# A change to a kernel

A Trainium2 kernel in raw Bass. Each change is traced through the code before it is run; then its result is given, and at the end why.

## The inputs

From the reference program:

~~~python
D_MODEL = 2048
BATCH = 1
SEQ = 512
DEPTH = 1
DEC_BATCH = 8
DEC_SEQ = 4
PAST_LEN = 4096
PAGE_SIZE = 128
HEAD_DIM = 64
ATT_WIDTH = D_MODEL // 4
ATT_HEADS = ATT_WIDTH // HEAD_DIM
ATT_KV_HEADS = ATT_HEADS // 4
ATT_GROUP = ATT_HEADS // ATT_KV_HEADS
ATT_KV_WIDTH = ATT_KV_HEADS * HEAD_DIM
WINDOW = 128
N_BUCKETS = 32
MAX_DISTANCE = 128
POOL_WIDTH = D_MODEL // 4
POOL_WINDOWS = (2, 4, 8, 16)
POOL_GROUPS = len(POOL_WINDOWS)
POOL_GROUP_DIM = POOL_WIDTH // POOL_GROUPS
POOL_BUF = max(POOL_WINDOWS) - 1
GLA_HEADS = 4
GLA_VALUE_WIDTH = D_MODEL // 2
GLA_KEY_WIDTH = GLA_VALUE_WIDTH // 2
GLA_DK = GLA_KEY_WIDTH // GLA_HEADS
GLA_DV = GLA_VALUE_WIDTH // GLA_HEADS
GLA_GATE_RANK = 16
GLA_GATE_TAU = 16.0
GLA_CHUNK = 32
MIX_WIDTH = ATT_WIDTH + POOL_WIDTH + GLA_VALUE_WIDTH
IN_SPLITS = (ATT_WIDTH, ATT_KV_WIDTH, ATT_KV_WIDTH, POOL_WIDTH,
             GLA_KEY_WIDTH, GLA_KEY_WIDTH, GLA_VALUE_WIDTH, GLA_VALUE_WIDTH)
N_MOD = 6
EPS = 1e-6
def setup_inputs(seed: int = 0) -> dict:
    key = jax.random.key(seed)
    ks = jax.random.split(key, 24)
    f32 = jnp.float32
    def nrm(k, shape, s=1.0):
        return jax.random.normal(k, shape, f32) * s
    lb = min(WINDOW, PAST_LEN)
    return {
        'x_prompt': nrm(ks[0], (BATCH, SEQ, D_MODEL)),
        'x_sample': nrm(ks[1], (DEC_BATCH, DEC_SEQ, D_MODEL)),
        'cache_win_k': nrm(ks[2], (DEPTH, DEC_BATCH, lb, ATT_KV_HEADS, HEAD_DIM)),
        'cache_win_v': nrm(ks[3], (DEPTH, DEC_BATCH, lb, ATT_KV_HEADS, HEAD_DIM)),
        'state_pool': nrm(ks[4], (DEPTH, DEC_BATCH, POOL_BUF, POOL_WIDTH)),
        'state_gla': nrm(ks[5], (DEPTH, DEC_BATCH, GLA_HEADS, GLA_DK, GLA_DV), 4.0),
        'c_prompt': nrm(ks[6], (BATCH, D_MODEL)),
        'c_sample': nrm(ks[7], (DEC_BATCH, D_MODEL)),
        'w_ada': nrm(ks[8], (DEPTH, D_MODEL, N_MOD * D_MODEL), 0.5 * D_MODEL ** -0.5),
        'b_ada': nrm(ks[9], (DEPTH, N_MOD * D_MODEL), 0.02),
        'g_mix': 1.0 + nrm(ks[10], (DEPTH, D_MODEL), 0.05),
        'g_ffn': 1.0 + nrm(ks[11], (DEPTH, D_MODEL), 0.05),
        'w_in': nrm(ks[12], (DEPTH, D_MODEL, IN_WIDTH), D_MODEL ** -0.5),
        'w_out': nrm(ks[13], (DEPTH, MIX_WIDTH, D_MODEL), MIX_WIDTH ** -0.5),
        'rel_bias': nrm(ks[14], (N_BUCKETS, ATT_HEADS), 0.5),
        'sinks': nrm(ks[15], (DEPTH, ATT_HEADS)),
        'w_pool': nrm(ks[16], (DEPTH, POOL_GROUPS, POOL_GROUP_DIM, POOL_GROUP_DIM), POOL_GROUP_DIM ** -0.5),
        'pool_scale': 1.0 + nrm(ks[17], (DEPTH, POOL_WIDTH), 0.1),
        'w_a2': nrm(ks[18], (DEPTH, GLA_GATE_RANK, GLA_KEY_WIDTH), GLA_GATE_RANK ** -0.5),
        'b_a2': nrm(ks[19], (DEPTH, GLA_KEY_WIDTH), 0.1),
        'g_gla': 1.0 + nrm(ks[20], (DEPTH, GLA_VALUE_WIDTH), 0.05),
        'w_gu': nrm(ks[21], (DEPTH, D_MODEL, 2 * D_FF), D_MODEL ** -0.5),
        'w_down': nrm(ks[22], (DEPTH, D_FF, D_MODEL), D_FF ** -0.5),
        'g_final': 1.0 + nrm(ks[23], (D_MODEL,), 0.05),
    }
def setup_inputs(seed=0):
    import zlib
    import numpy as np
    out = dict(_drawn_inputs(seed))
    spreads = {}
    factors = {'g_ffn': 4.081, 'rel_bias': 4.451, 'sinks': 23.727, 'pool_scale': 4.315, 'g_gla': 8.0}
    for name, (base, spread) in spreads.items():
        noise = np.random.default_rng([zlib.crc32(name.encode()), seed]).standard_normal(out[name].shape)
        drawn = base * np.exp(spread * noise) if base else spread * noise
        out[name] = __import__('jax').numpy.asarray(drawn.astype(out[name].dtype))
    for name, factor in factors.items():
        out[name] = (out[name] * factor).astype(out[name].dtype)
    return out
~~~

## The kernel

This version passes the check below. Parts that the changes do not touch are left out, as marked.

~~~python
from contextlib import ExitStack
import numpy as np
import concourse.bass as bass
from concourse import mybir
F32 = mybir.dt.float32
F32R = mybir.dt.float32r
I32 = mybir.dt.int32
ALU = mybir.AluOpType
ACT = mybir.ActivationFunctionType
AX_X = mybir.AxisListType.X
P = 128
D = 2048
KT = D // P
SEQ, DEC_B, DEC_T = 512, 8, 4
HPT, HST = SEQ // 2, DEC_B * DEC_T // 2
HT = HPT + HST
NT = 2 * HT
WIN, HD, KVH, GRP = 128, 64, 2, 4
NB = SEQ // WIN
BUF = 15
GH, DK, DV = 4, 128, 256
RANK = 16
CH = 32
# ... lines 24 to 32 left out
NSEQ = 1 + DEC_B * DEC_T
# ... lines 34 to 47 left out
LEAD = 3
# ... lines 49 to 71 left out
def scol(b):
    return HPT + b * DEC_T
# ... lines 74 to 96 left out
    out, at = {}, 0
# ... lines 98 to 101 left out
PRM, PRM_N = offsets([("g_mix", KT), ("g_ffn", KT), ("g_final", KT), ("b_ada", 96),
                      ("sinks", 8), ("sinks_dec", 4), ("c", KT * 9)])
CST, CST_N = offsets([("ident", P), ("sel", NSEQ), ("chunk_reset", NT), ("chunk_mask", P), ("dec_mask", 32),
                      ("dec_rows", DEC_B), ("dec_cols", DEC_B * 32), ("pool_inv", 64), ("ones", P), ("eps", 1)])
HP_AT, HP_N = offsets([("w_pool", P), ("w_a2", P), ("b_a2", 1), ("g_gla", 2), ("pool_scale", 1)])
MSK, MSK_N = offsets([("keep", 256), ("neg", 256), ("keep_dec", 320), ("neg_dec", 320)])
class At:
# ... lines 109 to 114 left out
    def div(self, m, scale=1, plus=0):
        return self.base // m * scale + plus
    def mod(self, m):
        return self.base % m
# ... lines 119 to 127 left out
def slots(s):
    lo, up = chunks(s)
# ... lines 130 to 134 left out
KEPT = 2 * NFC - 2
# ... lines 136 to 158 left out
def program(nc, ctx, ins, outs):
# ... lines 160 to 162 left out
    def sb(name, shape, dt=F32, at=None):
        n = int(np.prod(shape[1:])) * 4
        if at is None:
            at = spot[0]
            spot[0] = (at + n + 31) // 32 * 32
        return nc.alloc_sbuf_tensor_at(name, shape, dt, offset=at)
# ... lines 169 to 172 left out
    mod_at = spot[0]
    MOD = sb("MOD", [P, 4 * KT, NSEQ])
    CS = sb("CS", [P, KT, CP])
# ... lines 176 to 181 stand in the diff
    HH = sb("HH", [P, KT, NT], F32R)
    HL = sb("HL", [P, KT, NT], F32R)
    mix_at = spot[0]
# ... lines 185 to 193 left out
    KTT = sb("KTT", [P, NT])
    VTT = sb("VTT", [P, NT])
    VTK = sb("VTK", [P, NB + 1, P])
# ... lines 197 to 207 left out
    KC = sb("KC", [P, DEC_B, WIN])
    VC = sb("VC", [P, DEC_B, P])
# ... lines 210 to 213 left out
    PT = [sb(f"PT{i}", [P, 4, P]) for i in range(2)]
    LS = sb("LS", [P, KVH, 2, 160])
    PTN = sb("PTN", [32, 4, P])
    QS = sb("QS", [P, DEC_B, 32])
# ... lines 218 to 222 left out
    STD = sb("STD", [P, 32])
# ... lines 224 to 228 left out
    GQ = sb("GQ", [P, NT])
    GK = sb("GK", [P, NT])
    KDT = sb("KDT", [P, NB + 1, P])
    spot[0] = d_at
    v_at = spot[0]
    GV = [sb(f"GV{i}", [P, NT]) for i in range(2)]
    GG = [sb(f"GG{i}", [P, NT], at=v_at + i * tile_b) for i in range(2)]
    GVT = sb("GVT", [P, NB + 1, DV])
    gb_at = spot[0]
    GB = sb("GB", [P, NT])
    GT = sb("GT", [P, NT])
    OT = sb("OT", [P, NB, DV], at=gb_at)
    EB = sb("EB", [P, NT])
# ... lines 242 to 257 stand in the diff
    X1 = sb("X1", [P, KT, NT], at=x1_at)
    assert max(attn_end, gla_end, end0) <= nc.sbuf_usable_end, (attn_end, gla_end, end0, nc.sbuf_usable_end)
    half_b = HT * 4
# ... lines 261 to 297 left out
    PJ = ctx.enter_context(nc.psum_tensor("PJ", [P, 4, 512], F32))
    PS = ctx.enter_context(nc.psum_tensor("PS", [P, 4, 512], F32))
# ... lines 300 to 302 left out
    def cst(name):
        a, b = CST[name]
        return CN[:, a:b]
    ident, ones = cst("ident"), cst("ones")
    eps = cst("eps")
    def halves(ap):
        return ap.rearrange("p (a n) -> p a n", a=2)
    def pair(ap, stride, n):
        return bass.AP(ap.tensor, ap.offset, [ap.ap[0], [stride, 2], [1, n]], runtime_checks=ap.runtime_checks,
                       dep_tracking_offset=ap.dep_tracking_offset)
    def prompt(ap):
        return pair(ap, HPT + 2 * HST, HPT)
    def decode(ap):
        return ap[:, HPT:HPT + 2 * HST]
    def bank_prompt(ps):
        return pair(ps, 512 + HST, HPT)
    def o_block(b):
# ... lines 320 to 325 stand in the diff
        "small_in x_in cs_zero csil neg_sinks "
        "hi lo used "
        "ada_used ada_rows ada_t mod_done mod_scaled "
        "xsq acc sum_done rms rstd nrm nrm_aff nrm_dec h_hi h_lo "
        "masks_in cache_in bias_kept bias_done qs_zero up_zero kv_out v_t v_tok "
        "dec_q_packed dec_scores dec_logits dec_max dec_shift dec_exp dec_sink_exp dec_recip dec_probs dec_turned "
# ... lines 332 to 345 left out
    S = {n: ctx.enter_context(nc.semaphore(n)) for n in names}
# ... lines 347 to 384 left out
    def _(sp):
        lo, up = PRM["c"]
        sp.dma_start(CIN[:, :], ins["params"][:, lo:up]).then_inc(S["small_in"], 16)
        sp.dma_start(PR[:, :], ins["params"][:, 0:lo]).then_inc(S["small_in"], 16)
        sp.dma_start(CN[:, :], ins["consts"]).then_inc(S["small_in"], 16)
        lo, up = CST["sel"]
        for a in (0, 64):
            sp.dma_start(SEL[a:a + 64, :], ins["consts"][0:64, lo:up]).then_inc(S["small_in"], 16)
# ... lines 393 to 396 left out
        def load_ada(n):
# ... lines 398 to 405 left out
            for w in range(2):
                sp.dma_start(AR[n % AS][:, 2 * HB * w:2 * HB * w + 2 * HB].rearrange("p (k n) -> p k n", k=2),
                             ins["weights"][r + w].rearrange("p (k n) -> p k n", k=2)[:, :, c:c + HB]).then_inc(at, 16)
# ... lines 409 to 411 left out
        for n in range(ADA_V * A_FIRST):
            if n == AS:
                sp.dma_start(MIX[:, :, :], ins["xT"]).then_inc(S["x_in"], 16)
# ... lines 415 to 426 left out
        def load_group(s):
# ... lines 428 to 435 left out
            for j, r in enumerate(rows_of(s)):
                sp.dma_start(GR[s % 2][:, j, :], ins["weights"][r]).then_inc(group_in[s % 2], 16)
# ... lines 438 to 456 left out
    def _(g):
        g.memset(CS[:, :, :], 0.0).then_inc(S["cs_zero"], 1)
        g.wait_ge(S["xsq"], 2)
        g.tensor_tensor(AC0[:, :], QX0[0][:, :], QX0[1][:, :], ALU.add).then_inc(S["acc"], 1)
        for k in range(2, KT):
            g.wait_ge(S["xsq"], k + 1)
            g.wait_ge(S["acc"], k - 1)
            g.tensor_tensor(AC0[:, :], AC0[:, :], QX0[k % 4][:, :], ALU.add).then_inc(S["acc"], 1)
        for k in range(KT):
# ... lines 466 to 470 left out
            g.tensor_tensor(td, decode(MIX[:, k, :]), MOD[:, KT + k, 1:NSEQ], ALU.mult).then_inc(S["nrm_dec"], 1)
            g.wait_ge(S["nrm_dec"], 2 * k + 1)
            g.tensor_tensor(td, td, MOD[:, k, 1:NSEQ], ALU.add).then_inc(S["nrm_dec"], 1)
        g.wait_ge(S["h_lo"], KT)
# ... lines 475 to 487 stand in the diff
        for kv in range(KVH):
            g.tensor_tensor(SBT[:, kv], SBT[:, kv], mask("keep_dec").rearrange("p (g n) -> p g n", g=2), ALU.mult)\
                .then_inc(S["bias_kept"], 1)
        g.tensor_tensor(BT[:, :, :], BT[:, :, :], mask("keep").unsqueeze(1).broadcast_to([P, 8, 256]), ALU.mult)\
            .then_inc(S["bias_kept"], 1)
        g.wait_ge(S["bias_kept"], 3)
        for kv in range(KVH):
# ... lines 495 to 499 left out
        g.dma_start(HP[:, :], ins["head_params"][0]).then_inc(S["head_in"], 16)
        g.memset(ATT[:, :, :], 0.0).then_inc(S["gla_zero"], 1)
        g.memset(ATD[:, :], 0.0).then_inc(S["gla_zero"], 1)
        for m in (At(M_W["k"]), At(M_W["v"])):
            g.wait_ge(freed[m.mod(2)], left(m))
        for n, t in enumerate((KTT, VTT)):
            g.dma_start(outs["kv_prompt"][n], t[:, pcol(NB - 1):pcol(NB - 1) + WIN]).then_inc(S["kv_out"], 16)
            g.dma_start(outs["kv_dec"][n], decode(t[:, :])).then_inc(S["kv_out"], 16)
        g.wait_ge(S["cache_in"], 96)
        g.dma_start(outs["k_past"], KC[:, :, DEC_T:WIN]).then_inc(S["kv_out"], 16)
        g.dma_start(outs["v_past"], VC[DEC_T:WIN, :, :]).then_inc(S["kv_out"], 16)
        step = 0
        for q in range(4):
            m = At(M_U + q)
            g.wait_ge(freed[m.mod(2)], left(m))
            cur, cur_e = UP, UE[:, q]
            for i in range(q + 1):
# ... lines 517 to 521 left out
                g.tensor_tensor(WE[i % 2][:, :, lo - 1:], cur_e[:, :, lo - 1:],
                                cur_e[:, :, lo - 1 - n:BUF + DEC_T - n], ALU.add).then_inc(S["u_step"], 1)
# ... lines 524 to 526 left out
            lo, up = CST["pool_inv"]
# ... lines 528 to 544 left out
        for q in range(4):
            g.dma_start(outs["pool_dec"][:, q], UE[:, q, :, DEC_T:]).then_inc(S["ue_out"], 16)
        g.dma_start(outs["pool_prompt"], UO[:, :, :]).then_inc(S["ue_out"], 16)
        g.wait_ge(S["att_stored"], NB)
        g.wait_ge(S["kv_out"], 16 * 6)
        g.wait_ge(S["ue_out"], 80)
        g.memset(VR[:, :, :], 0.0).then_inc(S["gla_zero"], 1)
# ... lines 552 to 591 left out
        def load_x1(n):
            lo, up = X1_BACK[n:n + 2]
# ... lines 594 to 619 left out
    def _(a):
# ... lines 621 to 630 left out
        def rows(step, pair):
# ... lines 632 to 672 left out
        for n, name in enumerate(W_TILES[2:]):
            m, v = At(M_W[name]), At(T_W[name])
            hi(v + LEAD)
            if name == "q0":
# ... lines 677 to 680 left out
                a.activation(VTK[0:32, NB, :], PS[0:32, 1, 0:P], ACT.Copy).then_inc(S["v_tok"], 1)
            if name != "ga":
                rows(A_FIRST + n, (m + 1).mod(2))
            else:
                a.wait_ge(S["dec_shift"], 1)
                for i in range(4):
                    a.activation(LS[:, i // 2, i % 2], LS[:, i // 2, i % 2], ACT.Exp, bias=STD[:, i:i + 1],
                                 accum_out=STD[:, 8 + i:9 + i]).then_inc(S["dec_exp"], 1)
# ... lines 689 to 708 left out
        for q in range(4):
            k0 = 1 if q == 0 else 0
            for n in range(4):
# ... lines 712 to 714 left out
                for j in range(2):
                    a.activation(LG[n][:, j, 128 * k0:], LG[n][:, j, 128 * k0:], ACT.Exp, bias=st[:, j:j + 1],
                                 accum_out=st[:, 4 + j:5 + j]).then_inc(S["att_exp"], 1)
# ... lines 718 to 735 left out
            a.activation(UE[:, q, 4:8, BUF:], PJ[:, 2 * m.mod(2) + 1, 0:HST].rearrange("p (b t) -> p b t", t=DEC_T),
                         ACT.Copy).then_inc(freed[m.mod(2)], 1)
            m, v = m + 1, v + 2
        def at(h, name):
            x = HEAD_TILES.index(name)
            return At(M_HEAD + 6 * h + x), At(T_HEAD + 12 * h + 2 * x)
        for h in range(GH):
            def head_rows(name):
                rows(hb_in_head(h, name), (at(h, name)[0] + 1).mod(2))
            def by_token(e):
                a.wait_ge(S["gv_turned"], 4 * h + 2 * e + 1)
# ... lines 747 to 753 stand in the diff
            hi(v + (1 + LEAD))
            a.wait_ge(S["att_stored"], NB)
            a.wait_ge(S["kv_out"], 16 * 6)
            evacuate(m, v + 1, GQ[:, :])
            m, v = at(h, "gk")
            hi(v + LEAD)
# ... lines 760 to 762 left out
            a.activation(halves(MIX[:, 4 + h, :]), PS[:, 2:4, 0:HT], ACT.Identity,
                         scale=HP[:, HP_AT["pool_scale"][0]:HP_AT["pool_scale"][1]]).then_inc(S["pool_done"], 1)
            a.wait_ge(S["gate_abs"], h + 1)
            a.activation(GT[:, :], GT[:, :], ACT.Exp, scale=-1.0).then_inc(S["gate_exp"], 1)
            a.wait_ge(S["gate_exp"], h + 1)
            a.activation(GT[:, :], GT[:, :], ACT.Ln, bias=ones[:, 0:1]).then_inc(S["gate_ln"], 1)
            hi(v + (1 + LEAD))
            a.wait_ge(S["gate_sums"], h + 1)
            a.activation(EB[:, :], GT[:, :], ACT.Exp, scale=1.0 / TAU).then_inc(S["exp_b"], 1)
            a.activation(EN[:, :], GT[:, :], ACT.Exp, scale=-1.0 / TAU).then_inc(S["exp_minus_b"], 1)
            a.wait_ge(S["to_last"], 2 * h + 2)
            a.activation(ED[:, :], ED[:, :], ACT.Exp, scale=1.0 / TAU).then_inc(S["exp_to_last"], 1)
            evacuate(m, v + 1, GK[:, :])
            m, v = at(h, "gv0")
            hi(v + LEAD)
            a.wait_ge(S["k_turned"], 2 * h + 1)
# ... lines 779 to 785 stand in the diff
            m, v = at(h, "gv1")
            hi(v + LEAD)
            by_token(0)
            head_rows("gv1")
            hi(v + (1 + LEAD))
            evacuate(m, v + 1, GV[1][:, :])
            m, v = at(h, "gg0")
            hi(v + LEAD)
            by_token(1)
            head_rows("gg0")
            hi(v + (1 + LEAD))
            evacuate(m, v + 1, GG[0][:, :], ACT.Silu)
            m, v = at(h, "gg1")
            hi(v + LEAD)
            a.wait_ge(S["out_mm"], h + 1)
            a.wait_ge(S["gla_zero"], 3)
# ... lines 802 to 819 stand in the diff
            a.activation(HH[:, k, :], MIX[:, k, :], ACT.Copy).then_inc(S["h_hi"], 1)
        def square_x1(k):
            a.wait_ge(S["x1_done"], X1_STEPS + 32 * 2 + 2 * k + 2)
            a.wait_ge(S["x1_acc"], X1_SUMS + k + 1)
            a.activation(QXF[:, :], X1[:, k, :], ACT.Square).then_inc(S["x1_sq"], 1)
        def keep_x1(k, x1, square, out):
            a.activation(square, x1, ACT.Square).then_inc(S["x1_sq"], 1)
# ... lines 827 to 842 left out
        def hi_op(n):
            raw_ready(a, n)
            a.wait_ge(S["w_used"], n - 2) if n >= 3 else a.wait_ge(S["p_used"], 8 + (5, 7, 8)[n])
            a.activation(split_part(n, 0), operand(n), ACT.Copy).then_inc(S["w_hi"], 1)
        def slot(s, i):
            if i == 1:
# ... lines 849 to 853 left out
                a.activation(W1[:, :], (PS, PJ)[s % 2][:, 0, 0:HT], ACT.Copy).then_inc(S["copied"], 1)
            elif i == 2:
                a.wait_ge(S["w_used"], nth(s, 2))
                a.wait_ge(S["taken"], 2 * s - 1 if s > PLAIN else 2)
                a.activation(W5[:, :], (PS, PJ)[s % 2][:, 1, 0:HT], ACT.Copy).then_inc(S["copied"], 1)
            elif i == 3 and s < FT:
                a.wait_ge(S["w_used"], nth(s, 3))
                a.wait_ge(S["taken"], 2 * s)
                a.activation(SG[0][:, :], (PS, PJ)[s % 2][:, 0, 0:HT], ACT.Silu).then_inc(S["c11_read"], 1)
# ... lines 863 to 867 left out
        def parts_hi(p, n):
            x, up = AF[p % 2], AF[3 if p > KEPT else 2]
            at = KT // 2 - 2 + p % 2
            if n == 0:
                a.wait_ge(S["taken"], 2 * (4 * (p // 2) + p % 2 + 3))
                if p >= KEPT:
                    a.wait_ge(S["w_used"], nth(FT))
                    a.activation(HS[:, HS_AT[0], 0, at, :], x[:, 0:HT], ACT.Copy).then_inc(S["af_hi"], 1)
# ... lines 876 to 878 left out
                a.activation(SQ[:, 0, 0, :], x[:, 0:HT], ACT.Copy).then_inc(S["af_hi"], 1)
            elif n == 1:
                out = HS[:, HS_AT[1]:HS_AT[1] + 2, 0, at, :] if p >= KEPT else SQ[:, 0, 1:3, :]
                a.activation(out, halves(up[:, :]), ACT.Copy).then_inc(S["af_hi"], 1)
# ... lines 883 to 981 left out
    def _(d):
        def lo(v, n=HU):
            d.wait_ge(S["hi"], v.val(1))
            d.tensor_tensor(WL[v.mod(RAW)][:, 0:n], RW[v.mod(RAW)][:, 0:n], WH[v.mod(HIS)][:, 0:n].bitcast(F32),
                            ALU.subtract).then_inc(S["lo"], 1)
# ... lines 987 to 995 left out
        def scale_by(step, gain, first, n, k):
            d.wait_ge(S["mod_done"], step + 1)
            mod = MOD[:, first:first + n, :]
# ... lines 999 to 1085 left out
        def normalise(job, k0):
# ... lines 1087 to 1089 left out
            d.tensor_tensor(st[:, 10:12], st[:, 4:6], st[:, 6:8], ALU.add).then_inc(S["att_recip"], 1)
# ... lines 1091 to 1097 left out
        for q in range(4):
            k0 = 1 if q == 0 else 0
            for n in range(4):
                job, kv, pair = 4 * q + n, n % 2, n // 2
# ... lines 1102 to 1106 left out
                d.scalar_tensor_tensor(out=lg, in0=PS[:, n % 2, :].rearrange("p (j k) -> p j k", j=2)[:, :, 128 * k0:],
                                       scalar=HD ** -0.5, in1=BT[:, head:head + 2, 128 * k0:],
                                       op0=ALU.mult, op1=ALU.add).then_inc(S["att_logits"], 1)
# ... lines 1110 to 1127 left out
        def at(h, name):
            x = HEAD_TILES.index(name)
            return At(M_HEAD + 6 * h + x), At(T_HEAD + 12 * h + 2 * x)
        def mix_head(h):
            d.wait_ge(S["out_turned"], h + 1)
            for e in range(2):
                tile = MIX[:, 8 + 2 * h + e, :]
                g = HP_AT["g_gla"][0] + e
                gain = HP[:, g:g + 1]
                m = at(h, f"gg{e}")[0]
# ... lines 1138 to 1145 stand in the diff
                mod_part(hb_in_head(h, name), (at(h, name)[0] + 1).mod(2))
            def update(c):
                last = pcol(c, CH) + CH - 1
                d.wait_ge(S["chunk_mm"], NCH * h + c + 1)
                if c == 0:
                    d.wait_ge(S["head_in"], 16 * (h + 1))
                    d.tensor_copy(SS[1][:, :], chunk_up(c)).then_inc(S["state_up"], 1)
# ... lines 1153 to 1166 left out
            d.tensor_scalar(halves(GB[:, :]), PS[:, 0:2, 0:HT], HP[:, HP_AT["b_a2"][0]:HP_AT["b_a2"][1]], None,
                            ALU.add).then_inc(S["gate_x"], 1)
# ... lines 1169 to 1183 left out
            d.tensor_tensor(decode(ED[:, :]).rearrange("p (s t) -> p s t", t=DEC_T),
                            b[:, :, DEC_T - 1:DEC_T].broadcast_to([P, DEC_B, DEC_T]), b, ALU.subtract)\
                .then_inc(S["to_last"], 1)
            d.wait_ge(S["exp_b"], h + 1)
            m = at(h, "gq")[0]
            d.wait_ge(freed[m.mod(2)], left(m))
            d.scalar_tensor_tensor(out=GQ[:, :], in0=GQ[:, :], scalar=DK ** -0.5, in1=EB[:, :], op0=ALU.mult,
# ... lines 1191 to 1198 stand in the diff
            m = at(h, "gk")[0]
            d.wait_ge(S["exp_to_last"], h + 1)
            d.wait_ge(freed[m.mod(2)], left(m))
            d.tensor_tensor(ED[:, :], ED[:, :], GK[:, :], ALU.mult).then_inc(S["k_to_last"], 1)
            d.wait_ge(S["k_to_last"], h + 1)
            d.wait_ge(S["exp_minus_b"], h + 1)
            d.tensor_tensor(GK[:, :], GK[:, :], EN[:, :], ALU.mult).then_inc(S["k_decayed"], 1)
            lo(v + LEAD)
            lo(v + (1 + LEAD))
# ... lines 1208 to 1220 stand in the diff
            lo(v + LEAD)
            lo(v + (1 + LEAD))
            head_mod("gv1")
            v = at(h, "gg0")[1]
            lo(v + LEAD)
            for c in range(12):
                if c == 4:
                    lo(v + (1 + LEAD))
                if c == 8:
                    head_mod("gg0")
                update(c)
            v = at(h, "gg1")[1]
# ... lines 1233 to 1254 stand in the diff
                mix_head(GH - 1)
            d.wait_ge(S["h_hi"], KT + k + 1)
            d.tensor_tensor(HL[:, k, :], MIX[:, k, :], HH[:, k, :].bitcast(F32), ALU.subtract)\
                .then_inc(S["h_lo"], 1)
        def residual(m, k):
# ... lines 1260 to 1265 left out
            d.scalar_tensor_tensor(out=prompt(tile), in0=bank_prompt(banks(m)), scalar=MOD[:, gate, 0:1],
                                   in1=prompt(tile), op0=ALU.mult, op1=ALU.add).then_inc(freed[m.mod(2)], 1)
            d.wait_ge(S["x1_tmp"], k + 1)
            d.tensor_tensor(decode(tile), decode(tile), SC[:, :], ALU.add).then_inc(S["x1_done"], 1)
# ... lines 1270 to 1283 left out
        def half_residual(k, w):
# ... lines 1285 to 1297 left out
            d.tensor_tensor(x[:, dec], x[:, dec], SC[:, 0:HST], ALU.add).then_inc(S["x1_done"], 1)
# ... lines 1299 to 1302 left out
        def combine(s, n):
            a11, a21, a12, a22 = (weight_part(s, x) for x in ((0, 1, 2, 3) if s < FT else (0, 2, 1, 3)))
            if n == 0:
                d.wait_ge(group_in[s % 2], groups_in(s))
                d.tensor_tensor(a21, a21, a22, ALU.add).then_inc(S["combined"], 1)
# ... lines 1308 to 1318 left out
        def add_part(src, dst, out):
            d.tensor_tensor(out[:, :], dst[:, :], src, ALU.add).then_inc(S["sums"], 1)
# ... lines 1321 to 1387 left out
        def turn_parts(p, n):
            b11, b12 = (AF[p % 2][:, HT * a:HT * a + HT] for a in range(2))
            up, at = AF[3 if p > KEPT else 2], KT // 2 - 2 + p % 2
# ... lines 1391 to 1505 left out
    def _(e):
# ... lines 1507 to 1565 left out
        def project(m, v, side=None, halves_done=0):
            e.wait_ge(freed[m.mod(2)], left(m, 0))
# ... lines 1568 to 1575 left out
        def project_two(m, v, ready, halves_done, side=None):
            for t in range(2):
                if m.base + t >= 2:
                    e.wait_ge(freed[(m + t).mod(2)], left(m + t, 0))
# ... lines 1580 to 1599 left out
        def v_by_token():
            e.wait_ge(freed[M_W["v"] % 2], left(At(M_W["v"])))
            e.wait_ge(S["rms"], 1)
            for b in range(NB):
                mm = e.transpose(PS[:, 0, WIN * b:WIN * b + WIN], VTT[:, pcol(b):pcol(b) + WIN], ident)
            mm.then_inc(S["v_t"], 1)
            e.transpose(PS[0:32, 1, 0:P], decode(VTT[:, :]), ident).then_inc(S["v_t"], 1)
        def dec_scores():
# ... lines 1608 to 1620 stand in the diff
                mm = e.transpose(PS[:, 2, P * n:P * n + P], LS[:, n // 2, n % 2, 0:WIN], ident)
            mm.then_inc(S["dec_turned"], 1)
            for n in range(4):
                mm = e.transpose(PS[0:32, 3, P * n:P * n + P], LS[:, n // 2, n % 2, WIN:160], ident)
# ... lines 1625 to 1637 stand in the diff
        for n, name in enumerate(W_TILES[2:]):
            m, side = At(M_W[name]), jobs.get(name, {})
            if name != "ga":
# ... lines 1641 to 1643 left out
        def scores(q, pair):
# ... lines 1645 to 1649 left out
            for j in range(2):
                for kb in range(1 if q == 0 else 0, 2):
                    keys, at = pcol(q - 1 + kb), 256 * j + WIN * kb
                    for kv in range(KVH):
                        rows = slice(HD * kv, HD * kv + HD)
# ... lines 1655 to 1668 left out
        def values(q, pair):
# ... lines 1670 to 1673 left out
            for j in range(2):
                for kb in range(k0, 2):
                    for kv in range(KVH):
                        rows = slice(HD * kv, HD * kv + HD)
# ... lines 1678 to 1690 left out
        def at(h, name):
            x = HEAD_TILES.index(name)
            return At(M_HEAD + 6 * h + x), At(T_HEAD + 12 * h + 2 * x)
        def o_turn(h):
            e.wait_ge(S["out_scaled_a"], 3 * (h + 1))
            e.wait_ge(S["out_scaled_d"], 2 * h + 2)
            e.wait_ge(S["seq_up"], DEC_B * (h + 1))
# ... lines 1698 to 1705 stand in the diff
                if h:
                    e.wait_ge(S["mixed"], 2 * h)
                lo, up = HP_AT["w_a2"]
                for w in range(2):
                    mm = e.matmul(PS[:, w, 0:HT], HP[0:RANK, lo:up], GA[0:RANK, HT * w:HT * w + HT],
                                  start=True, stop=True)
                mm.then_inc(S["gate_mm"], 1)
            def pool_group():
                e.wait_ge(S["att_stored"], NB)
                e.wait_ge(S["u_step"], sum(U_STEPS[:h + 1]))
                lo, up = HP_AT["w_pool"]
                for w in range(2):
                    mm = e.matmul(PS[:, 2 + w, 0:HT], HP[:, lo:up], MIX[:, 4 + h, HT * w:HT * w + HT],
                                  start=True, stop=True)
                mm.then_inc(S["pool_mm"], 1)
            def k_by_token():
                e.wait_ge(S["k_to_last"], h + 1)
# ... lines 1723 to 1729 stand in the diff
                e.wait_ge(S["pool_done"], h + 1)
                for b in range(NB):
                    mm = e.matmul(PS[:, 2, P * b:P * b + P], GK[:, pcol(b):pcol(b) + P], GQ[:, pcol(b):pcol(b) + P],
                                  start=True, stop=True)
                mm.then_inc(S["a_mm"], 1)
                e.matmul(PS[0:32, 3, 0:32], decode(GK[:, :]), decode(GQ[:, :]), start=True, stop=True)\
                    .then_inc(S["a_mm"], 1)
            def v_turn(x):
                m = at(h, f"gv{x}")[0]
                e.wait_ge(freed[m.mod(2)], left(m))
                if x == 0:
                    e.wait_ge(S["k_by_token"], 2 * h + 2)
                else:
                    e.wait_ge(S["gv_by_token"], 4 * h + 2)
# ... lines 1744 to 1750 stand in the diff
                    e.wait_ge(S["gv_by_token"], 4 * h + 4)
                    e.wait_ge(S["a_masked"], 2 * h + 2)
                else:
                    e.wait_ge(S["state_up"], NCH * h + 2 * n)
                for c in (2 * n, 2 * n + 1):
                    rows = slice(CH * (c % 4), CH * (c % 4) + CH)
# ... lines 1757 to 1760 left out
            def block_out(b):
                e.wait_ge(S["state_up"], NCH * h + 4 * b + 3)
                for j in range(4):
                    c, rows = 4 * b + j, slice(CH * j, CH * j + CH)
                    if c:
                        at = pcol(c, CH)
                        mm = e.matmul(o_block(b)[rows, :], GQ[:, at:at + CH], SS[c % STATES][:, :],
# ... lines 1768 to 1791 stand in the diff
                project(m, v, joined(*sides, ada_beside(m, b, k_half, k_turn)), b)
            beside("gq", 6, 11, {4: [lambda: o_turn(h - 1)]} if h else {})
            beside("gk", 4, 10, {2: [gates], 5: [pool_group]})
            beside("gv0", 6, 12, {4: [k_by_token], 9: [inside]})
            beside("gv1", 6, 11, {4: [lambda: v_turn(0)]})
            def chunks_of(k, n):
# ... lines 1798 to 1805 stand in the diff
        def sum_half(w):
            e.wait_ge(S["x1_acc"], X1_SUMS)
            e.wait_ge(S["x1_sq"], KT + 2 * w)
            for n, x in enumerate((AC, QX[0], QX[1])):
                mm = e.matmul(PJ[:, 2 * w, 0:HT], ones, x[:, HT * w:HT * w + HT], start=(n == 0), stop=(n == 2))
            mm.then_inc(S["sum_done"], 1)
        def last_two():
            m, v = At(M_OUT + KT - 2), At(T_OUT + 2 * (KT - 2))
            for t in range(2):
                e.wait_ge(freed[(m + t).mod(2)], left(m + t, 0))
# ... lines 1816 to 1916 left out
    at = np.cumsum([0, 512, 128, 128, 512, 512, 512, 1024, 1024, RANK])
# ... lines 1918 to 1941 left out
def constants():
# ... lines 1943 to 1966 left out
    put("dec_cols", np.tile((np.arange(DEC_B)[:, None] == s[None] // DEC_T).astype(np.float32).reshape(1, -1), (P, 1)))
# ... lines 1968 to 1977 left out
    past, new = np.arange(WIN), np.arange(32)
# ... lines 1979 to 1995 left out
def kernel(x_prompt, x_sample, cache_win_k, cache_win_v, state_pool, state_gla, c_prompt, c_sample,
# ... lines 1997 to 2000 left out
    consts, masks = constants()
# ... lines 2002 to 2012 left out
    bias, bias_dec = biases(np.asarray(rel_bias))
# ... lines 2014 to 2030 left out
    ins = {n: nc.dram_tensor(f"in_{n}", x.shape, F32, kind="ExternalInput").ap() for n, x in arrays.items()}
# ... lines 2032 to 2045 left out
~~~

## The check

Each version is built for the chip and then run in the instruction-level simulator with its race detector on. The run must end, and the outputs must be finite and agree with the reference within bounds. A version can fail by a data race, a semaphore race, a deadlock, NaN or inf, wrong values, a read of memory that it has not written, or a refusal by the build. The simulator fills memory that was never written with NaN and refuses most reads of bytes that still belong to an earlier tile.

## Change 1, to the kernel above

~~~diff
--- before.py
+++ after.py
@@ -176,6 +176,7 @@
     ADAR = sb("ADAR", [P, HB])
     SEL = sb("SEL", [P, NSEQ])
     NS = sb("NS", [P, 12])
+    DR = sb("DR", [P, DEC_B])
     cn_at = spot[0]
     CN = sb("CN", [P, CST_N])
     hs_at = spot[0]
@@ -242,16 +243,16 @@
     en_at = spot[0]
     EN = sb("EN", [P, NT])
     ED = sb("ED", [P, NT])
-    KDM = sb("KDM", [32, DEC_B, P], at=en_at)
+    KDM = sb("KDM", [P, 2, P], at=en_at)
     QDM = sb("QDM", [P, DEC_B, 32])
-    OTD = sb("OTD", [32, DV])
+    OTD = sb("OTD", [P, DV])
     VR = sb("VR", [P, 3, NB + 1])
     SS = [sb(f"SS{i}", [P, DV]) for i in range(2)]
     SS += [sb(f"SS{i + 2}", [P, DV], at=gb_at + 4 * DV * i) for i in range(STATES - 2)]
     SD = sb("SD", [P, DEC_B, DV])
     assert spot[0] >= mk_at
     ATT = sb("ATT", [P, NB, P])
-    ATD = sb("ATD", [32, 32])
+    ATD = sb("ATD", [P, 64])
     HP = sb("HP", [P, HP_N])
     gla_end = spot[0]
     x1_at = (nc.sbuf_usable_end - KT * tile_b) // 32 * 32
@@ -320,6 +321,12 @@
         return PS[:, b // 2, DV * (b % 2):DV * (b % 2) + DV]
     def chunk_up(c):
         return PS[:, 2 + c % 2, 0:DV]
+    def windows(t):
+        x = decode(t)
+        return bass.AP(x.tensor, x.offset, [x.ap[0], [2 * DEC_T, 4], [1, 32]], runtime_checks=x.runtime_checks,
+                       dep_tracking_offset=x.dep_tracking_offset)
+    def dec_out():
+        return PS[:, 3, DV:2 * DV]
     def bank_decode(ps):
         return pair(ps[:, 0, HPT:], 512 - HPT, HST)
     names = (
@@ -475,13 +482,16 @@
         g.dma_start(BT[:, :, :], ins["bias"]).then_inc(S["masks_in"], 16)
         g.dma_start(SBT[:, :, :, :], ins["bias_dec"]).then_inc(S["masks_in"], 16)
         g.dma_start(MK[:, :], ins["masks"]).then_inc(S["masks_in"], 16)
+        lo, up = CST["dec_rows"]
+        for j in range(4):
+            g.dma_start(DR[32 * j:32 * j + 32, :], ins["consts"][0:32, lo:up]).then_inc(S["masks_in"], 16)
         g.dma_start(KC[:, :, :], ins["k_cache"]).then_inc(S["cache_in"], 16)
         g.dma_start(VC[:, :, :], ins["v_cache"]).then_inc(S["cache_in"], 16)
         for q in range(4):
             g.dma_start(UE[:, q, :, 0:BUF], ins["pool_state"][:, q]).then_inc(S["cache_in"], 16)
         g.memset(QS[:, :, :], 0.0).then_inc(S["qs_zero"], 1)
         g.memset(UP[:, 0:16], 0.0).then_inc(S["up_zero"], 1)
-        g.wait_ge(S["masks_in"], 48)
+        g.wait_ge(S["masks_in"], 48 + 64)
         def mask(name):
             lo, up = MSK[name]
             return MK[:, lo:up]
@@ -747,7 +757,7 @@
                 a.activation(GVT[:, 0:NB, P * e:P * e + P], PS[:, 0, :].rearrange("p (b d) -> p b d", b=NB),
                              ACT.Copy).then_inc(S["gv_by_token"], 1)
                 a.wait_ge(S["gv_turned"], 4 * h + 2 * e + 2)
-                a.activation(GVT[0:32, NB, P * e:P * e + P], PS[0:32, 1, 0:P], ACT.Copy).then_inc(S["gv_by_token"], 1)
+                a.activation(GVT[:, NB, P * e:P * e + P], PS[:, 1, 0:P], ACT.Copy).then_inc(S["gv_by_token"], 1)
             m, v = at(h, "gq")
             hi(v + LEAD)
             head_rows("gq")
@@ -779,7 +789,7 @@
             a.activation(KDT[:, 0:NB, :], PS[:, 0, :].rearrange("p (b d) -> p b d", b=NB), ACT.Copy)\
                 .then_inc(S["k_by_token"], 1)
             a.wait_ge(S["k_turned"], 2 * h + 2)
-            a.activation(KDT[0:32, NB, :], PS[0:32, 1, 0:P], ACT.Copy).then_inc(S["k_by_token"], 1)
+            a.activation(KDT[:, NB, :], PS[:, 1, 0:P], ACT.Copy).then_inc(S["k_by_token"], 1)
             head_rows("gv0")
             hi(v + (1 + LEAD))
             evacuate(m, v + 1, GV[0][:, :])
@@ -802,18 +812,16 @@
             for b in range(NB):
                 a.activation(OT[:, b, :], o_block(b), ACT.Square, accum_out=VR[:, 0, b:b + 1])\
                     .then_inc(S["out_sq"], 1)
+            a.wait_ge(S["dec_out_mm"], h + 1)
+            a.activation(OTD[:, :], dec_out(), ACT.Square, accum_out=VR[:, 0, NB:NB + 1]).then_inc(S["out_sq"], 1)
+            a.wait_ge(S["out_sq"], (NB + 1) * (h + 1))
+            a.activation(VR[:, 1, :], VR[:, 0, :], ACT.Sqrt, bias=eps, scale=1.0 / DV).then_inc(S["norm_rms"], 1)
             head_rows("gg1")
             hi(v + (1 + LEAD))
-            a.wait_ge(S["dec_out_mm"], h + 1)
-            a.activation(OTD[:, :], PS[0:32, 3, 0:DV], ACT.Square, accum_out=VR[0:32, 0, NB:NB + 1])\
-                .then_inc(S["out_sq"], 1)
-            a.wait_ge(S["out_sq"], (NB + 1) * (h + 1))
-            a.activation(VR[:, 1, :], VR[:, 0, :], ACT.Sqrt, bias=eps, scale=1.0 / DV).then_inc(S["norm_rms"], 1)
             a.wait_ge(S["norm_r"], h + 1)
             for b in range(NB // 2):
                 a.activation(OT[:, b, :], o_block(b), ACT.Copy, scale=VR[:, 2, b:b + 1]).then_inc(S["out_scaled_a"], 1)
-            a.activation(OTD[:, :], PS[0:32, 3, 0:DV], ACT.Copy, scale=VR[0:32, 2, NB:NB + 1])\
-                .then_inc(S["out_scaled_a"], 1)
+            a.activation(OTD[:, :], dec_out(), ACT.Copy, scale=VR[:, 2, NB:NB + 1]).then_inc(S["out_scaled_a"], 1)
             evacuate(m, v + 1, GG[1][:, :], ACT.Silu)
         for k in range(KT):
             a.wait_ge(S["mixed"], 2 * GH - (KT - 1 - k if k >= KT - 2 else 2))
@@ -1138,8 +1146,10 @@
                 d.wait_ge(freed[m.mod(2)], left(m))
                 d.scalar_tensor_tensor(out=prompt(tile), in0=PS[:, e, :].rearrange("p (a n) -> p a n", a=2),
                                        scalar=gain, in1=prompt(GG[e][:, :]), op0=ALU.mult, op1=ALU.mult)
-                d.scalar_tensor_tensor(out=decode(tile), in0=PS[:, 2, 32 * e:32 * e + 32], scalar=gain,
-                                       in1=decode(GG[e][:, :]), op0=ALU.mult, op1=ALU.mult)\
+                d.scalar_tensor_tensor(out=decode(tile).rearrange("p (j t) -> p j t", j=4),
+                                       in0=PS[:, 2, P * e:P * e + P].rearrange("p (j c) -> p j c", j=4)[:, :, 0:8],
+                                       scalar=gain, in1=decode(GG[e][:, :]).rearrange("p (j t) -> p j t", j=4),
+                                       op0=ALU.mult, op1=ALU.mult)\
                     .then_inc(S["mixed"], 1)
         for h in range(GH):
             def head_mod(name):
@@ -1191,8 +1201,9 @@
                                    op1=ALU.mult).then_inc(S["q_decayed"], 1)
             d.wait_ge(S["q_decayed"], h + 1)
             d.wait_ge(S["u_step"], sum(U_STEPS))
-            d.tensor_tensor(QDM[:, :, :], decode(GQ[:, :]).unsqueeze(1).broadcast_to([P, DEC_B, 32]),
-                            cst("dec_cols").rearrange("p (b c) -> p b c", b=DEC_B), ALU.mult).then_inc(S["q_by_seq"], 1)
+            cols = cst("dec_cols")[:, 0:64].rearrange("p (g c) -> p g c", g=2).unsqueeze(2).broadcast_to([P, 2, 4, 32])
+            d.tensor_tensor(QDM[:, :, :].rearrange("p (g j) c -> p g j c", g=2), windows(GQ[:, :]).unsqueeze(1).broadcast_to([P, 2, 4, 32]), cols, ALU.mult)\
+                .then_inc(S["q_by_seq"], 1)
             lo(v + (1 + LEAD))
             head_mod("gk")
             v = at(h, "gv0")[1]
@@ -1208,13 +1219,14 @@
             d.wait_ge(S["k_decayed"], h + 1)
             d.wait_ge(S["a_mm"], 2 * h + 2)
             d.wait_ge(S["k_by_token"], 2 * h + 2)
-            d.tensor_tensor(KDM[:, :, :], KDT[0:32, NB, :].unsqueeze(1).broadcast_to([32, DEC_B, P]),
-                            cst("dec_rows")[0:32, :].unsqueeze(2).broadcast_to([32, DEC_B, P]), ALU.mult)\
-                .then_inc(S["k_by_seq"], 1)
+            d.wait_ge(S["masks_in"], 48 + 64)
+            for n in range(2):
+                mm = d.tensor_scalar(KDM[:, n, :], KDT[:, NB, :], DR[:, n:n + 1], None, ALU.mult)
+            mm.then_inc(S["k_by_seq"], 1)
             d.wait_ge(S["gla_zero"], 2)
             d.copy_predicated(ATT[:, :, :], cst("chunk_mask").bitcast(I32).unsqueeze(1).broadcast_to([P, NB, P]),
                               PS[:, 2, :].rearrange("p (b t) -> p b t", b=NB)).then_inc(S["a_masked"], 1)
-            d.copy_predicated(ATD[:, :], cst("dec_mask")[0:32, :].bitcast(I32), PS[0:32, 3, 0:32])\
+            d.copy_predicated(ATD[0:32, 0:32], cst("dec_mask")[0:32, :].bitcast(I32), PS[0:32, 3, 0:32])\
                 .then_inc(S["a_masked"], 1)
             head_mod("gv0")
             v = at(h, "gv1")[1]
@@ -1233,22 +1245,26 @@
             lo(v + LEAD)
             for c in range(12, NCH):
                 update(c)
-            for b in range(DEC_B):
-                if b == 4:
-                    lo(v + (1 + LEAD))
-                if b == 5:
-                    head_mod("gg1")
+            def seq_update(x):
+                b = 2 * (x % 4) + x // 4
                 last = scol(b) + DEC_T - 1
-                d.wait_ge(S["seq_mm"], DEC_B * h + b + 1)
+                d.wait_ge(S["seq_mm"], DEC_B * h + x + 1)
                 d.scalar_tensor_tensor(out=SD[:, b, :], in0=SD[:, b, :], scalar=EB[:, last:last + 1],
-                                       in1=PS[:, 2, 0:DV], op0=ALU.mult, op1=ALU.add)\
-                    .then_inc(S["seq_up"], 1)
+                                       in1=chunk_up(x), op0=ALU.mult, op1=ALU.add).then_inc(S["seq_up"], 1)
+            for b in range(2):
+                seq_update(b)
+            lo(v + (1 + LEAD))
+            for b in range(2, 4):
+                seq_update(b)
+            head_mod("gg1")
             d.wait_ge(S["norm_rms"], h + 1)
             d.reciprocal(VR[:, 2, :], VR[:, 1, :]).then_inc(S["norm_r"], 1)
             d.wait_ge(S["norm_r"], h + 1)
             for b in range(NB // 2, NB):
                 d.tensor_scalar(OT[:, b, :], o_block(b), VR[:, 2, b:b + 1], None, ALU.mult)\
                     .then_inc(S["out_scaled_d"], 1)
+            for b in range(4, DEC_B):
+                seq_update(b)
         scale_by(A_FIRST + N_HB - 1, "g_ffn", 0, KT, 0)
         for k in range(KT):
             if k == 6:
@@ -1608,13 +1624,15 @@
             e.wait_ge(S["dec_q_packed"], 2)
             e.wait_ge(S["cache_in"], 96)
             e.wait_ge(S["v_tok"], 2)
-            for kv in range(KVH):
-                rows = slice(HD * kv, HD * kv + HD)
+            for new in range(2):
                 for b in range(DEC_B):
-                    out = PS[32 * (b % 4):32 * (b % 4) + 32, kv, 160 * (b // 4):160 * (b // 4) + 160]
-                    e.matmul(out[:, 0:WIN], QS[rows, b, :], KC[rows, b, :], start=True, stop=True)
-                    mm = e.matmul(out[:, WIN:160], QS[rows, b, :], decode(KTT[rows, :]), start=True, stop=True)
-                mm.then_inc(S["dec_scores"], 1)
+                    for kv in range(KVH):
+                        rows = slice(HD * kv, HD * kv + HD)
+                        out = PS[32 * (b % 4):32 * (b % 4) + 32, kv, 160 * (b // 4):160 * (b // 4) + 160]
+                        keys, at = (decode(KTT[rows, :]), slice(WIN, 160)) if new else (KC[rows, b, :], slice(0, WIN))
+                        mm = e.matmul(out[:, at], QS[rows, b, :], keys, start=True, stop=True)
+                        if new and b == DEC_B - 1:
+                            mm.then_inc(S["dec_scores"], 1)
         def dec_turn():
             e.wait_ge(S["dec_probs"], 1)
             for n in range(4):
@@ -1625,13 +1643,13 @@
             mm.then_inc(S["dec_turned"], 1)
         def dec_values():
             e.wait_ge(S["dec_by_key"], 2)
-            for kv in range(KVH):
-                rows = slice(HD * kv, HD * kv + HD)
+            for new in range(2):
                 for b in range(DEC_B):
-                    n, r = 2 * kv + b // 4, 32 * (b % 4)
-                    out = PS[rows, 0, 16 * b:16 * b + 16]
-                    e.matmul(out, VC[:, b, rows], PT[0][:, n, r:r + 16], start=True, stop=False)
-                    mm = e.matmul(out, VTK[0:32, NB, rows], PTN[:, n, r:r + 16], start=False, stop=True)
+                    for kv in range(KVH):
+                        rows, n, r = slice(HD * kv, HD * kv + HD), 2 * kv + b // 4, 32 * (b % 4)
+                        values, probs = (VTK[0:32, NB, rows], PTN) if new else (VC[:, b, rows], PT[0])
+                        mm = e.matmul(PS[rows, 0, 16 * b:16 * b + 16], values, probs[:, n, r:r + 16],
+                                      start=not new, stop=bool(new), skip_group_check=True)
             mm.then_inc(S["dec_values"], 1)
         project_two(At(0), At(0), 0, A_FIRST)
         jobs = {"q0": {4: [v_by_token]}, "ga": {4: [dec_scores], 10: [dec_turn], 13: [dec_values]}}
@@ -1698,8 +1716,13 @@
             for x in range(2):
                 for b in range(NB):
                     e.transpose(PS[:, x, P * b:P * b + P], OT[:, b, P * x:P * x + P], ident)
-                mm = e.transpose(PS[:, 2, 32 * x:32 * x + 32], OTD[:, P * x:P * x + P], ident[0:32, 0:32])
+                mm = e.transpose(PS[:, 2, P * x:P * x + P], OTD[:, P * x:P * x + P], ident)
             mm.then_inc(S["out_turned"], 1)
+        def turn_windows(t):
+            for j in range(4):
+                at = scol(2 * j)
+                mm = e.matmul(PS[32 * j:32 * j + 32, 1, 0:P], t[:, at:at + 32], ident, start=True, stop=True)
+            return mm
         for h in range(GH):
             def gates():
                 e.wait_ge(S["head_in"], 16 * (h + 1))
@@ -1723,7 +1746,7 @@
                 for b in range(NB):
                     mm = e.transpose(PS[:, 0, P * b:P * b + P], ED[:, pcol(b):pcol(b) + P], ident)
                 mm.then_inc(S["k_turned"], 1)
-                e.transpose(PS[0:32, 1, 0:P], decode(ED[:, :]), ident).then_inc(S["k_turned"], 1)
+                turn_windows(ED).then_inc(S["k_turned"], 1)
             def inside():
                 e.wait_ge(S["q_decayed"], h + 1)
                 e.wait_ge(S["k_decayed"], h + 1)
@@ -1744,7 +1767,7 @@
                 for b in range(NB):
                     mm = e.transpose(PS[:, 0, P * b:P * b + P], GV[x][:, pcol(b):pcol(b) + P], ident)
                 mm.then_inc(S["gv_turned"], 1)
-                e.transpose(PS[0:32, 1, 0:P], decode(GV[x][:, :]), ident).then_inc(S["gv_turned"], 1)
+                turn_windows(GV[x]).then_inc(S["gv_turned"], 1)
             def pair_up(n):
                 b = n // 2
                 if n == 0:
@@ -1768,24 +1791,26 @@
                                       start=False, stop=True, skip_group_check=True)
                 if b == NB - 1:
                     mm.then_inc(S["out_mm"], 1)
-            def sequence(b):
-                out = PS[0:32, 3, 0:DV]
-                if b == 0:
+            def dec_outs():
+                e.wait_ge(S["state_in"], 16 * (h + 1))
+                e.wait_ge(S["q_by_seq"], h + 1)
+                for n in range(3):
+                    for j in range(4):
+                        x, y = (ATD[:, 2 * DEC_T * j:2 * DEC_T * j + 32], GVT[:, NB, :]) if n == 2 else \
+                            (QDM[:, 4 * n + j, :], SD[:, 2 * j + n, :])
+                        mm = e.matmul(dec_out()[32 * j:32 * j + 32, :], x, y, start=(n == 0), stop=(n == 2),
+                                      skip_group_check=True)
+                mm.then_inc(S["dec_out_mm"], 1)
+            def seq_pair(n):
+                if n == 0:
                     e.wait_ge(S["state_up"], NCH * (h + 1))
-                    e.wait_ge(S["state_in"], 16 * (h + 1))
                     e.wait_ge(S["k_by_seq"], h + 1)
-                    e.wait_ge(S["q_by_seq"], h + 1)
-                mm = e.matmul(out, QDM[:, b, :], SD[:, b, :], start=(b == 0), stop=(b == DEC_B - 1))
-                if b == 0:
-                    e.matmul(out, ATD[:, :], GVT[0:32, NB, :], start=False, stop=False)
-                if b == DEC_B - 1:
-                    mm.then_inc(S["dec_out_mm"], 1)
-                if b:
-                    e.wait_ge(S["seq_up"], DEC_B * h + b)
-                e.matmul(PS[:, 2, 0:DV], KDM[:, b, :], GVT[0:32, NB, :], start=True, stop=True)\
-                    .then_inc(S["seq_mm"], 1)
-            def spread(k, f, ns):
-                return {k + j: [lambda c=c: f(c)] for j, c in enumerate(ns)}
+                else:
+                    e.wait_ge(S["seq_up"], DEC_B * h + 2 * n)
+                for x in (2 * n, 2 * n + 1):
+                    rows = slice(32 * (x % 4), 32 * (x % 4) + 32)
+                    e.matmul(chunk_up(x), KDM[rows, x // 4, :], GVT[rows, NB, :], start=True, stop=True)\
+                        .then_inc(S["seq_mm"], 1)
             def beside(name, k_half, k_turn, *sides):
                 b = hb_in_head(h, name)
                 m, v = at(h, name)
@@ -1798,8 +1823,8 @@
                 jobs = [lambda: pair_up(n)]
                 return {k: [lambda: block_out(n // 2 - 1)] + jobs if n and n % 2 == 0 else jobs}
             beside("gg0", 4, 10, {3: [lambda: v_turn(1)]}, *[chunks_of(5 + 2 * n, n) for n in range(6)])
-            beside("gg1", 5, 10, chunks_of(1, 6), chunks_of(3, 7), {5: [lambda: block_out(NB - 1)]},
-                   spread(6, sequence, range(DEC_B)))
+            beside("gg1", 5, 10, chunks_of(1, 6), chunks_of(3, 7), {3: [dec_outs], 5: [lambda: block_out(NB - 1)]},
+                   {k: [lambda n=n: seq_pair(n)] for n, k in enumerate((7, 9, 12, 14))})
         project_two(At(M_OUT), At(T_OUT), KT, A_FIRST + N_HB, {4: [lambda: o_turn(GH - 1)]})
         for k in range(2, KT - 2):
             project(At(M_OUT + k), At(T_OUT + 2 * k))
~~~

### Trace

1. The diff, in order.
   - New `DR [P, 8]`. `KDM` becomes `[P, 2, P]` at `en_at`, `OTD` `[P, DV]`, `ATD` `[P, 64]`.
   - New helpers `windows` and `dec_out()` = `PS[:, 3, 256:512]`.
   - Four DMAs fill `DR`; `masks_in` now reaches 112.
   - ACT copies all of `PS[:, 1, 0:P]` to `GVT` and `KDT`. `OTD` squares move before `head_rows("gg1")`.
   - DVE: `mix_head` reads strided blocks of bank 2; `QDM`, `KDM` and `ATD` are formed anew; `seq_update` reads `chunk_up(x)`.
   - PE: `dec_scores` and `dec_values` loops are reordered; `turn_windows`, `dec_outs` and `seq_pair` are new; the `gg1` schedule changes.

2. Space. `DR` adds 32 bytes and `ATD` 128. `KDM` shrinks from 4096 to 1024 bytes, inside `EN` (544 × 4 = 2176). The total cannot be formed from the printed lines; growth is small.

3. Do the windows read in bounds? HPT = 256, HST = 16, NT = 544. `scol(2 * j)` is 256, 264, 272, 280; the last window ends at 312, below 544. Columns 288 to 311 are prompt columns of `ED`, `GV` and `GQ`, written by full-width instructions. Closed.

4. Does the masking select the right sequences? `dec_cols[:, 0:64]` passes local columns 0..3 (g=0) and 4..7 (g=1). `QDM[:, 4*n+j]` is therefore sequence 2j+n, paired with `SD[:, 2*j+n]`. `DR[32j+r, n]` is one for r // 4 == n, so `KDM[32j.., n]` is also sequence 2j+n. `b = 2 * (x % 4) + x // 4` agrees: x=0 gives 0, x=3 gives 6, x=4 gives 1, x=7 gives 7.

5. Operands. The `QDM` inputs have free patterns (2,4,32), three dims with partitions apart, which fits a three-dim operand. `DR[:, n:n+1]` is a per-partition scalar in SBUF. `ATD` is memset in full, so rows 32..127 and columns 32..63 are zero, and window 3 (columns 24..55) reads written bytes. A zero `OTD` row meets `bias=eps` before the reciprocal, so no infinity arises there.

6. `KDM` lifetime. DVE writes it after `k_decayed`, when `EN` has been read. `EN` is rewritten after `gate_sums` of the next head, which DVE reaches only after `seq_update(7)` waited `seq_mm` 8(h+1). No reuse hazard remains.

7. `turn_windows` writes bank 1 in all four quadrants. Before it, `k_to_last` or `gv_by_token` is awaited, and the ACT copy of bank 1 is counted before the next writer. Ordered.

8. `dec_scores`. Bank kv and rows 64·kv differ between neighbours, and every matmul starts and stops alone. The two increments come at new=1, b=7, kv=0 then kv=1, with the other bank still being written after the first. That holds.

9. `dec_values`. The loop is now `for new in range(2)` outside `for b`, with `start=not new` and `skip_group_check=True`. Outputs are 16 columns each in bank 0. For kv=0 the trips are: new=0, b=0 start, columns 0..15; b=1 start, columns 16..31; up to b=7, columns 112..127. The Trainium skill's PSUM page says a `first_mm` matmul clears the bits of the whole 2 KiB bank on the quadrants written. After b=7 only columns 112..127 have set bits. With new=1, b=0 to b=6 then overwrite, and the past-key part of the values is lost for seven sequences. Before, each b ran start then accumulate at once, so no group stood open. Finite wrong attention results follow, visible only in the final comparison.

10. `dec_outs`. Its n=0 matmuls start in four different quadrants, one per j, and n=1, 2 add in the same quadrant. No other start intervenes on the PE queue. The accumulation itself is sound.

11. Who else uses bank 3 while `dec_outs` writes it? `chunk_up(c)` is `PS[:, 2 + c % 2, 0:DV]`, so every odd chunk is in bank 3 columns 0..255. In `gg1`, step 3 has `pair_up(7)` followed by `dec_outs`. For h=0, `pair_up(7)` waits `state_up` 14 and issues c=14 (bank 2) and c=15 (bank 3). `dec_outs` then waits only `state_in` 16 and `q_by_seq` 1, neither of which says anything of chunk 15. DVE `update(15)` waits `chunk_mm` 16 and reads bank 3 on all quadrants. The PE may write `dec_out()` in the same bank during that read.

12. Does any line close this? The removed `sequence(0)` held `e.wait_ge(S["state_up"], NCH * (h + 1))` before its first write to bank 3. That wait now stands in `seq_pair(0)`, step 7, after `dec_outs`. The last wait on `state_up` before `dec_outs` is at 14, so `update(15)` is not covered. The suspicion stays open.

13. Do disjoint columns help? The Trainium skill's PSUM page says a TensorE write against a VectorE read in one bank × quadrant collides even at disjoint columns, and the hardware does not arbitrate. The twelve matmuls follow the chunk-15 matmul on the PE queue, so the overlap is also likely in time.

14. Same bank later: ACT reads `dec_out()` for Square after `dec_out_mm`, while `seq_pair(0)` writes `chunk_up(1)` into bank 3, waiting only `state_up` 16 and `k_by_seq`. `seq_update(1)` on DVE also reads bank 3. Nothing printed orders either against the ACT read. Before, sequence updates stayed in bank 2 and the output in bank 3.

15. Remaining places. `mix_head` reads `P * e` blocks, columns 0..7 of each 32, as `o_turn` writes them. `VR` is memset on all partitions. `seq_up` still counts 8 per head, and `seq_pair(n)` waits 2n, which DVE reaches before `norm_rms` for n = 1, 2. ACT's Square needs no later PE job, so no cycle is seen.

16. Weighing. Two faults stand: lost accumulation in `dec_values`, seen at the final comparison, and unordered accesses of different engines to bank 3, certain in the dependency order for every head and met by the race detector during the run. The forecast is a PSUM bank conflict reported as a data race; wrong values are what would remain if it were not reported.

Verdict before the run: it fails with a data race (chance of passing: 5 in 100).

### Result

The version failed with a data race.

~~~text
PsumBankConflict: PSUM bank conflict (core 0): DVE READ(PS) and the earlier PE WRITE(PS) both use PSUM bank 7, partitions 0-31, and nothing orders them: the earlier instruction is PE instruction #2274 and engine DVE is only synchronized with PE instructions through #2265.
Prior Instruction I-12950 :  PE Matmult out=[dt.float32@PS_set+1792:[[2048, 32], [1, 256]]] in=[dt.float32@GVT_128_set+1024:[[1280, 128], [1, 256]], dt.float32@ATD_146_set:[[64, 128], [1, 32]]] start_tensor_calc=False stop_tensor_calc=True tile_size=(128, 32) tile_position=(0, 0) 
Current Instruction I-5895 : DVE TensorScalarPtr wait:S[state_up]>=15 out=[dt.float32@SS1_140_set:[[256, 128], [1, 256]]] in=[dt.float32@SS0_139_set:[[256, 128], [1, 256]], dt.float32@EB_132_set+543:[[544, 128], [1, 1]], dt.float32@PS_set+1536:[[2048, 128], [1, 256]]] op0=AluOpType.mult reverse0=False op1=AluOpType.add reverse1=False apply_transpose=False is_tensor_scalar_addr=False is_scalar_tensor_tensor=True is_tensor_tensor_scan=False negate_second_output=False  update:S[state_up]++1
~~~

## Trying a fix

Steps 11 and 12 found it: PE #2274 is a `dec_outs` matmul and DVE's I-5895 is `update(15)`, both in bank 7, `PS[:, 3]`; #2265 is chunk 15's matmul. `dec_outs` needs `state_up` 16(h + 1). The faults of steps 14 and 9 are mended too.

~~~diff
--- before.py
+++ after.py
@@ -1251,10 +1251,9 @@
                 d.wait_ge(S["seq_mm"], DEC_B * h + x + 1)
                 d.scalar_tensor_tensor(out=SD[:, b, :], in0=SD[:, b, :], scalar=EB[:, last:last + 1],
-                                       in1=chunk_up(x), op0=ALU.mult, op1=ALU.add).then_inc(S["seq_up"], 1)
-            for b in range(2):
+                                       in1=chunk_up(0), op0=ALU.mult, op1=ALU.add).then_inc(S["seq_up"], 1)
+            for b in range(3):
                 seq_update(b)
             lo(v + (1 + LEAD))
-            for b in range(2, 4):
-                seq_update(b)
+            seq_update(3)
             head_mod("gg1")
             d.wait_ge(S["norm_rms"], h + 1)
@@ -1650,5 +1649,5 @@
                         values, probs = (VTK[0:32, NB, rows], PTN) if new else (VC[:, b, rows], PT[0])
                         mm = e.matmul(PS[rows, 0, 16 * b:16 * b + 16], values, probs[:, n, r:r + 16],
-                                      start=not new, stop=bool(new), skip_group_check=True)
+                                      start=not new and b == 0, stop=bool(new), skip_group_check=True)
             mm.then_inc(S["dec_values"], 1)
         project_two(At(0), At(0), 0, A_FIRST)
@@ -1793,4 +1792,5 @@
                     mm.then_inc(S["out_mm"], 1)
             def dec_outs():
+                e.wait_ge(S["state_up"], NCH * (h + 1))
                 e.wait_ge(S["state_in"], 16 * (h + 1))
                 e.wait_ge(S["q_by_seq"], h + 1)
@@ -1804,11 +1804,10 @@
             def seq_pair(n):
                 if n == 0:
-                    e.wait_ge(S["state_up"], NCH * (h + 1))
                     e.wait_ge(S["k_by_seq"], h + 1)
-                else:
-                    e.wait_ge(S["seq_up"], DEC_B * h + 2 * n)
                 for x in (2 * n, 2 * n + 1):
+                    if x:
+                        e.wait_ge(S["seq_up"], DEC_B * h + x)
                     rows = slice(32 * (x % 4), 32 * (x % 4) + 32)
-                    e.matmul(chunk_up(x), KDM[rows, x // 4, :], GVT[rows, NB, :], start=True, stop=True)\
+                    e.matmul(chunk_up(0), KDM[rows, x // 4, :], GVT[rows, NB, :], start=True, stop=True)\
                         .then_inc(S["seq_mm"], 1)
             def beside(name, k_half, k_turn, *sides):
~~~

The wait puts `dec_outs` after `update(15)`; sequence updates stay in bank 2, away from ACT's reads of `dec_out()`, and each matmul waits for the preceding update. One start per `kv` keeps the past values. The new risk is a stall at step 9 or 12: updates 0 to 2 now precede `lo`, and update 4 follows the norm, whose PE inputs are issued by step 10. Left-out waits and another hidden fault remain risks. Chance of passing: 80 in 100.

The patched version passed the check.

The pass confirms that no reported conflict remains and that the outputs agree; the patched version was not run on a chip. The patch cures the fault. It gives up the overlap of `dec_outs` with `update(15)` and the two alternating banks of the sequence updates. "each matmul waits for the preceding update" is false for x = 0: `if x:` skips it, and `dec_outs`'s wait covers it. The hunks for steps 9 and 14 were not tested alone.

## Why change 1 failed

The PSUM page of the Trainium skill gives the rule: two engines that access one bank and quadrant at the same time collide even at disjoint columns. Before the change, the `NCH * (h + 1)` wait in `sequence(0)` kept every write of the decode output behind the last chunk's read. A chip would be harmed too if the accesses overlap: that page says the hardware does not arbitrate, and colliding reads mostly return wrong data.

The trace in hindsight. The forecast was right. Steps 11 to 13 decided it.

Step 7 is false in "`k_to_last` or `gv_by_token` is awaited": `v_turn(0)` waits `k_by_token` at 2h+2. Its conclusion stands. Step 4 takes the contents of `dec_rows` from left-out lines.

The first result settles steps 11 and 12. It did not reach step 14, ACT reading `dec_out()` against the write and read of `chunk_up(1)`. The patched version keeps the sequence updates in bank 2, one at a time, so that pairing is gone.

Step 9, the lost accumulation in `dec_values`, was not tested alone either: that job stands before `dec_outs` on the PE queue, but the failing run stopped before the outputs were compared. The patched version starts only at b = 0 for each `kv`. The two `kv` use different quadrants, and later past-key matmuls find clear bits in their own columns and overwrite, so the new-key matmuls add.

To carry over. When a PE job is moved earlier or a block is split, follow each removed wait to its new place and check every PSUM bank accessed before it for another engine's read or write in the same quadrant that nothing orders, disjoint columns included.
